# A change to a kernel

A Trainium2 kernel in raw Bass. Each change is traced through the code before it is run; then its result is given, and at the end why.

## The inputs

From the reference program:

~~~python
D_MODEL = 1024
BATCH = 1
SEQ = 256
DEPTH = 2
GRID_W = 64
CTX_LEN = 256
N_MIXERS = 4
EPS = 1e-6
ROPE_THETA = 10000.0
Q_BLOCK = 128
FNET_GROUPS = 8
FNET_GROUP_DIM = D_MODEL // FNET_GROUPS
DIFF_HEAD_DIM = 64
DIFF_HEADS = D_MODEL // (2 * DIFF_HEAD_DIM)
HGRN_EXPAND = 128
HGRN_HEADS = D_MODEL // HGRN_EXPAND
HGRN_HEAD_V = D_MODEL // HGRN_HEADS
HGRN_FORGET_DIM = HGRN_HEADS * HGRN_EXPAND
HGRN_CHUNK = 64
GQA_HEAD_DIM = 128
GQA_Q_HEADS = D_MODEL // GQA_HEAD_DIM
GQA_KV_HEADS = 2
GQA_GROUP = GQA_Q_HEADS // GQA_KV_HEADS
D_FF = -(-8 * D_MODEL // (3 * 256)) * 256
N_FNET_LAYERS = len(range(0, DEPTH, N_MIXERS))
N_DIFF_LAYERS = len(range(1, DEPTH, N_MIXERS))
N_HGRN_LAYERS = len(range(2, DEPTH, N_MIXERS))
N_GQA_LAYERS = len(range(3, DEPTH, N_MIXERS))
DEPTH_2 = 1
D_MIX = D_MODEL
D_LRU = D_MIX // 2
LRU_HEADS = 8
LRU_HEAD_DIM = D_LRU // LRU_HEADS
CONV_WIDTH = 4
LRU_C = 8.0
D_GLA = D_MIX - D_LRU
GLA_HEADS = 4
GLA_DV = D_GLA // GLA_HEADS
TOP_K = 2
def setup_inputs(seed=0):
    out = dict(first_inputs(seed))
    for name, value in second_inputs(seed + 1).items():
        if name != "x":
            out[name + "_2"] = value
    return out
def setup_inputs(seed=0):
    import zlib
    import numpy as np
    out = dict(_drawn_inputs(seed))
    spreads = {}
    factors = {'diff_q_gain': 3.458,
     'diff_k_gain': 4.78,
     'lru_br_2': 18.485,
     'lru_bi_2': 3.961,
     'gla_ba_2': 8.0,
     'b_coarse_2': 8.0,
     'b_fine_2': 8.0,
     'diff_subln_gain': 2.671}
    for name, (base, spread) in spreads.items():
        noise = np.random.default_rng([zlib.crc32(name.encode()), seed]).standard_normal(out[name].shape)
        drawn = base * np.exp(spread * noise) if base else spread * noise
        out[name] = __import__('jax').numpy.asarray(drawn.astype(out[name].dtype))
    for name, factor in factors.items():
        out[name] = (out[name] * factor).astype(out[name].dtype)
    return out
~~~

## The kernel

This version passes the check below. Parts that the changes do not touch are left out, as marked.

~~~python
import math
from contextlib import ExitStack
import numpy as np
import concourse.bass as bass
from concourse import mybir
F32 = mybir.dt.float32
F32R = mybir.dt.float32r
I32 = mybir.dt.int32
U32 = mybir.dt.uint32
ALU = mybir.AluOpType
ACT = mybir.ActivationFunctionType
AX = mybir.AxisListType.X
P = 128
D = 1024
KC = 8
L = 256
L2 = 512
DFF = 2816
FC = DFF // P
# ... lines 20 to 25 stand in the diff
RING2 = 18
SMALL_SLOT, TMP_SLOT = 17, 16
SLOTS = 64
COLS = [("ada0", 48), ("ada1", 48), ("ada2", 48), ("ng", 32), ("fb", 8), ("gmix", 8), ("gffn", 8),
        ("gfin", 8), ("cw", 16), ("cb", 4), ("br", 4), ("bi", 4), ("lam", 4), ("gba", 2), ("gn", 1),
        ("sg", 1), ("cond0", 16), ("cond2", 8)]
CAT = {}
NCOL = 0
for _n, _k in COLS:
    CAT[_n] = (NCOL, NCOL + _k)
    NCOL += _k
CONS = [("ident", 128), ("ones", 128), ("causal", 128), ("iota", 8), ("slot", 64), ("tri", 128), ("sel", 8)]
KAT = {}
NCON = 0
for _n, _k in CONS:
    KAT[_n] = (NCON, NCON + _k)
    NCON += _k
NDFT = 768
ROPE = [("lamrow", 256), ("qgain", 256), ("kgain", 256), ("cosr", 128), ("sinr", 128)]
RAT = {}
NRO = 0
for _n, _k in ROPE:
    RAT[_n] = (NRO, NRO + _k)
    NRO += _k
ROWS = [("rbias", 36)]
WTAIL = [("wrt", KC * 36), ("wlr", KC * 16), ("wr", 512), ("wi", 512)]
SMALL = ROWS + WTAIL
SAT = {}
NSM = 0
for _n, _k in SMALL:
    SAT[_n] = (NSM, NSM + _k)
    NSM += _k
SETS = [(layer, s) for layer in range(3) for s in range(3)]
DIN = (0, 4, 1, 5, 2, 6, 3, 7, 8, 9, 10, 11)
WIN = (0, 1, 4, 5, 6, 7, 2, 3, 8, 9)
SPLIT = [("fnet", b) for b in range(4)]
for _l in range(2):
    SPLIT += [("fin", _l, b) for b in range(22)] + [("fout", _l, half, kb) for half in range(2) for kb in range(6)]
    if _l == 0:
        SPLIT += [("din", b) for b in DIN] + [("dout", b) for b in range(4)]
# ... lines 66 to 107 left out
class Signal:
    def __init__(self, sem, events):
        self.sem, self.value, self.count, self.total = sem, {}, 0, len(events)
# ... lines 111 to 115 left out
    def up(self, *name):
        self.count += 1
        assert self.value[name] == self.count, name
        return self.sem, 1
    def end(self):
        return self.sem, self.total
class Chain:
    def __init__(self, sem):
        self.sem, self.count = sem, 0
    def up(self):
        self.count += 1
        return self.sem, 1
    def now(self):
        return self.sem, self.count
def program(nc, wblk, cols_d, cons_d, small_d, wa2_d, xin_d, xnat_d, dft_d, rope_d, out_d):
    ctx = ExitStack()
    with ctx:
# ... lines 133 to 144 left out
        rst = sb("rst", [P, 2, L2])
        tmp = sb("tmp", [P, 4, L2])
        mod = sb("mod", [P, 3, 96])
        amod = sb("amod", [P, 80])
        pick = sb("pick", [P, 2, 32])
        tiny = sb("tiny", [P, 256])
# ... lines 151 to 164 left out
        xnat = own("xnat", [P, 4, D])
# ... lines 166 to 199 left out
        osp = own("outs", [P, 2, D], F32R)
# ... lines 201 to 206 left out
        h2 = [sb("h2hi", [P, 2, D], F32R), sb("h2lo", [P, 2, D], F32R)]
# ... lines 208 to 212 left out
        bank = [twin[i // 2][:, (i % 2) * 512:(i % 2 + 1) * 512] for i in range(8)]
# ... lines 214 to 242 left out
        eps = lcol[:, 60:61]
# ... lines 244 to 257 left out
        SUM_BANK = (None, 5, 3, 5, 3, 5, 4)
# ... lines 259 to 307 left out
        s_zero = signal("cleared", [("cact",), ("eps",), ("pick",), ("lx",), ("sT",)])
# ... lines 309 to 323 left out
        s_root = signal("roots", [(r,) for r in range(1, 7)])
# ... lines 325 to 435 left out
        xsq, xrec = tiny[:, 0:4], tiny[:, 4:8]
# ... lines 437 to 458 left out
        pbufs = [pbuf[:, 0, :, :], pbuf[:, 1, :, :], rst[:, :, :]]
# ... lines 460 to 463 left out
        mneg, esum, erec = tiny[:, 0:32], tiny[:, 32:64], tiny[:, 64:96]
        ratio, osq, oms, ofac = (tiny[:, 96 + 16 * i:112 + 16 * i] for i in range(4))
        usum, urec = tiny[:, 160:176], tiny[:, 176:192]
# ... lines 467 to 491 left out
        groot, gdiag = tiny[:, 0:8], part(mx, 10512 + 3 * L2, 8, P)
# ... lines 493 to 500 left out
        sTb = [rst[:, 0, :], rst[:, 1, :]]
# ... lines 502 to 511 left out
        sgb, hrow = rst[:, 0, :], rst[:, 1, :]
        hidT = xT[:, 4:8, L:L2].rearrange("p k (j n) -> p j k n", j=2)
        gslot = tiny[:, 200:202]
        A5 = NORM_A[5, 0]
        wsum, crow, rstd = rst[:, 1, 0:36], rst[:, 1, 64:100], rst[:, 1, 128:130]
        both = tiny.rearrange("p (t a) -> p t a", t=2)
        chosen = rst[:, 1, 192:256].rearrange("p (t g x) -> p t g x", t=2, g=4)
# ... lines 519 to 591 left out
        def pe_sums(e, r, cs=range(KC)):
            n = NORM_N[r]
            for c in cs:
# ... lines 595 to 598 left out
                t = e.matmul(bank[SUM_BANK[r]][:, 0:n], ones, NORM_SQ[r][:, c, 0:n], start=c == 0, stop=c == KC - 1)
            if cs[-1] == KC - 1:
                t.then_inc(*s_sum.up(r))
        def pe(e):
# ... lines 603 to 1157 left out
            e.wait_ge(*s_root.at(5))
# ... lines 1159 to 1171 left out
            with e.Else():
                s_sum.count -= 1
# ... lines 1174 to 1293 left out
        def pe_dense(e):
            s_rel.count = 0
            r_gxp.count = 2
# ... lines 1297 to 1301 left out
            e.matmul(bank[7][:, 0:L], ones, rst[:, 0, 0:L], start=True, stop=True).then_inc(*d_bc.up("bc"))
# ... lines 1303 to 1325 left out
            def up(p):
                for i in range(2):
                    x = 2 * p + i
                    e.wait_ge(*d_selv.at(x))
                    e.wait_ge(*d_cta.at("comb"))
                    if p:
                        e.wait_ge(*d_hid.at(2 * p - 2, 3))
                    e.matmul(bank[4 + i][:, 0:L], selb[0:NE, :], combT[0:NE, :], start=True, stop=True).then_inc(*d_selp.up(x))
                all_tokens(p, "eg")
                all_tokens(p, "eu")
# ... lines 1336 to 1342 left out
                        if tag in LAST:
                            e.wait_ge(s_upper[LAST.index(tag)], 16)
                        for q in range(4):
                            for k in range(4):
                                if q == 0 and half == 0:
                                    e.wait_ge(*d_hw.at(x, k))
                                t = e.matmul(acc(4 * half + q), w[:, k, q * P:(q + 1) * P], hide[:, p % 2, i, k, :],
                                             start=p == 0 and i == 0 and q % 2 == 0 and k == 0, stop=p == NP - 1 and i == 1 and k == 3,
                                             skip_group_check=True)
                        t.then_inc(*s_rel.up(*tag))
            for p in range(NP + 1):
                if p < NP:
                    up(p)
                if p >= 1:
                    down(p - 1)
        own_a = Chain(sem("act_own"))
        def act(e):
            at = [0]
            def split(upto):
                while at[0] < min(upto, 4 * len(SPLIT)):
                    m, h = divmod(at[0], 4)
                    at[0] += 1
                    w, hi, _ = quarter(m, h)
                    if h == 0:
                        e.wait_ge(*landed(SPLIT[m]))
                        if m >= 2:
                            e.wait_ge(*s_wmm.at("done", m - 2))
                    e.activation(hi, w, ACT.Copy).then_inc(*s_hi.up(m, h))
            def arow_of(i):
                e.wait_ge(*s_adam.at("rows", i))
                if i:
                    e.wait_ge(*s_adat.at(i - 1))
                e.activation(arow[:, :], bank[7][:, :], ACT.Copy).then_inc(*s_arow.up(i))
            def square(r, c, ready):
                n = NORM_N[r]
                ready(c)
                e.activation(NORM_SQ[r][:, c, 0:n], xT[:, c, 0:n], ACT.Square).then_inc(*s_sqa.up(r, c))
            def squares(r, ready, cs):
                for c in cs:
                    square(r, c, ready)
# ... lines 1383 to 1389 stand in the diff
                for c in range(KC):
                    for s, (a, b) in enumerate(NORM_STREAMS[r]):
                        if c == 0:
                            e.wait_ge(*modulated(layer, s, chunk6))
                        e.wait_ge(*s_ny.at(r, c, s))
                        e.activation(dst[:, c, a:b], NORM_SQ[r][:, c, a:b], ACT.Identity, bias=modcol(layer, s, chunk6, c)).then_inc(*s_nh.up(r, c, s))
            e.dma_start(cols[:, :], cols_d).then_inc(s_cols, 16)
            e.dma_start(dft[:, :], dft_d).then_inc(s_dft, 16)
            e.dma_start(cons[:, :], cons_d).then_inc(s_cons, 16)
            e.wait_ge(*s_zero.at("cact"))
            e.wait_ge(s_cols, 16)
            e.activation(cact[:, 0, :, 0:2], col("cond0", 0, 16).rearrange("p (k s) -> p k s", s=2), ACT.Silu).then_inc(*s_cond.up("c0"))
            e.activation(cact[:, 1, :, 0:1], col("cond2", 0, 8).rearrange("p (k s) -> p k s", s=1), ACT.Silu).then_inc(*s_cond.up("c2"))
            for t in range(4):
                e.wait_ge(s_tile[t], 16)
                e.activation(zflat[:, t * D:(t + 1) * D], xnat[:, t, :], ACT.Square, accum_out=xsq[:, t:t + 1]).then_inc(*s_xsum.up(t))
            e.wait_ge(*s_zero.at("eps"))
            e.wait_ge(*s_xsum.end())
            e.activation(xsq, xsq, ACT.Sqrt, bias=eps, scale=1.0 / D).then_inc(*s_xroot.up(0))
            split(4)
            arow_of(0)
            def keep_sines(c):
                e.wait_ge(*s_d2.at(c))
                if c >= 2:
                    e.wait_ge(*s_d2s.at(c - 2))
                e.activation(qsum[:, c % 2, :, :], sines(c), ACT.Copy).then_inc(*s_d2q.up(c))
            def high_fnet(c):
                e.wait_ge(*s_d2s.at(c))
                e.activation(yh[:, c, :], fsum[:, c % 2, :, :].rearrange("p s n -> p (s n)"), ACT.Copy).then_inc(*s_d2h.up(c))
            def scale_spectrum(c):
                e.wait_ge(*s_d1.at(c))
                for s in range(2):
                    t = e.activation(Z[:, c, s, :], bank[FIRST[c]][:, s * L:(s + 1) * L], ACT.Copy, scale=NORM_A[0, s][:, c:c + 1])
                t.then_inc(*s_za.up(c))
            e.wait_ge(*s_a0.at(0))
            scale_spectrum(0)
            scale_spectrum(2)
            for c in range(KC):
                keep_sines(c)
                if c < 2:
                    scale_spectrum(4 + 2 * c)
                if c:
                    high_fnet(c - 1)
            high_fnet(KC - 1)
            for c in range(KC):
                if c % 2 == 0:
                    split(4 * (c // 2 + 2))
                e.wait_ge(*s_wmm.at("fnet", c // 2, c % 2))
                if c >= 4:
                    e.wait_ge(*s_fnx.at(c - 4, 1))
                e.activation(tmp[:, c % 4, :], fnet_bank(c)[:, :], ACT.Identity, bias=col("fb", c)).then_inc(*s_fna.up(c))
                if c == 0:
                    arow_of(1)
                if c == 6:
                    arow_of(2)
                if c >= 4:
                    for a in {4: (0,), 5: (2,), 6: (), 7: (4, 6)}[c]:
                        square(1, a, lambda a: e.wait_ge(*s_fnx.at(a, 1)))
            def ffn(layer, ready, after_norm, after_fin, after_block):
                n = FN[layer]
                nsp = NSP[layer]
                hid, hsp, sil = FHID[layer], FHSP[layer], FSIL[layer]
                def high_pair(half, k):
                    e.wait_ge(*s_hid.at(layer, k))
                    before = k - nsp if k >= nsp else FC - 1 - (FC - 1 - k) % nsp
                    if k >= nsp:
                        e.wait_ge(*s_wmm.at("fout", layer, half, before))
                    elif half and before < FC - 1:
                        e.wait_ge(*s_wmm.at("fout", layer, 0, before))
                    elif half:
                        e.wait_ge(*s_wmm.at("fend", layer, 0, 3))
# ... lines 1461 to 1466 stand in the diff
                after_norm()
                for bp in range(11):
                    for what in range(2):
                        split(4 * (BLK["fin", layer, 2 * bp + what] + 2))
                        for m in range(2):
                            if what == 0:
                                e.wait_ge(*s_wmm.at("fin", layer, 2 * bp, m))
                                if bp:
                                    e.wait_ge(*s_hid.at(layer, 2 * bp - 2 + m))
                                e.activation(sil[:, m, 0:n], bank[(4 * bp + m) % 6][:, 0:n], ACT.Silu).then_inc(*s_sil.up(layer, bp, m))
                        if (bp, what) == (10, 0):
                            for k in range(nsp):
                                high_pair(0, k)
                        after_fin(2 * bp + what)
                for half in range(2):
                    pairs_done = 0 if half else nsp
                    for kb in range(6):
                        kn = 4 if kb < 5 else 2
                        m = BLK["fout", layer, half, kb]
                        for kk in range(kn):
                            while pairs_done < min(FC, 4 * kb + kk + nsp):
                                high_pair(half, pairs_done)
                                pairs_done += 1
                            split(4 * (m + 1) + (kk + 1) * (4 // kn))
                        after_block(6 * half + kb)
            def early2(j):
                if j == 2:
                    arow_of(5)
                    e.dma_start(rope, rope_d).then_inc(s_rope_in, 16)
                if j in (8, 9):
                    a = 2 * (j - 8)
                    e.wait_ge(*s_hpl.at(0, 1, a))
                    square(2, a, lambda c: e.wait_ge(*s_fx.at(0, c, 1)))
            ffn(0, None, lambda: None,
# ... lines 1501 to 1506 stand in the diff
            high(2)
            def keep_unit(u):
                what, b, pr = UNITS[u]
                dst = (qT if what == "q" else kT)[:, 2 * b:2 * b + 2, pr * L:(pr + 1) * L]
                e.wait_ge(*s_ut.at(u))
                e.activation(dst, unit_turned(u)[:, :].rearrange("p (h n) -> p h n", h=2), ACT.Copy).then_inc(*s_uk.up(u))
            for u in range(12):
                if UNITS[u][2] == 0 and u > 1:
                    split(4 * (BLK[unit_block(u)] + 2))
                if u == 10:
                    arow_of(6)
                e.wait_ge(*s_wmm.at(*unit_block(u), UNITS[u][2]))
                if u in (0, 2):
                    split(4 * (BLK["din", DIN[2 + u // 2]] + 1))
                e.activation(usq, bank[u % 4][:, :], ACT.Square).then_inc(*s_usq.up(u))
                e.wait_ge(*s_uss.at(u))
                e.activation(usum[:, 8 * (u % 2):8 * (u % 2) + 8], usum[:, 8 * (u % 2):8 * (u % 2) + 8], ACT.Sqrt, bias=eps,
                             scale=1.0 / 64).then_inc(*s_uroot.up(u))
                if u == 3:
                    keep_unit(0)
                if u >= 3:
                    keep_unit(u - 2)
            def exps(j):
                e.wait_ge(*s_smax.at(j))
                if j >= 3:
                    e.wait_ge(*s_ptr.at(j - 3))
                for c in range(2):
                    t = e.activation(pbufs[j % 3][:, c, :], score_bank(j)[:, c * L2:(c + 1) * L2], ACT.Exp, bias=mneg[:, 2 * j + c:2 * j + c + 1],
                                     accum_out=esum[:, 2 * j + c:2 * j + c + 1])
                t.then_inc(*s_sexp.up(j))
            def keep_tiles(i):
                b, pr = i // 2, i % 2
                e.wait_ge(*s_wmm.at("din", 8 + b, pr))
                if b >= 2:
                    e.wait_ge(*s_val.at(4 * b - 5))
                e.activation(vt[:, b % 2, 2 * pr:2 * pr + 2, :], bank[i % 2][:, :].rearrange("p (m n) -> p m n", m=2), ACT.Copy).then_inc(*s_vk.up(i))
            def keep_values(j):
                src = bank[7][:, (j % 2) * P:(j % 2 + 1) * P]
                e.wait_ge(*s_val.at(j))
                e.activation(oq[:, j, :], src, ACT.Copy)
                e.activation(diag_sq, src, ACT.Square, accum_out=osq[:, j:j + 1]).then_inc(*s_o.up(j))
            def root_values(i):
                e.wait_ge(*s_osum.at(i))
                e.activation(oms[:, 8 * i:8 * i + 8], oms[:, 8 * i:8 * i + 8], ACT.Sqrt, bias=eps, scale=1.0 / P).then_inc(*s_oroot.up(i))
            def high_values(h):
                e.wait_ge(*s_ot.at(h))
                e.activation(high_low(h)[0], turned_bank(h), ACT.Copy, scale=sgc).then_inc(*s_oh.up(h))
            for i in range(20):
                if i % 4 == 0 and i < 16:
                    split(4 * (BLK["din", 8 + i // 4] + 2))
                if i == 0:
                    keep_unit(10)
                    e.wait_ge(*s_lam.at("sum"))
                    e.activation(lcol[:, 2:4], lcol[:, 0:2], ACT.Exp).then_inc(*s_lexp.up("exp"))
# ... lines 1561 to 1571 left out
                if i == 1:
                    keep_unit(11)
                if i >= 4:
                    keep_values(i - 4)
                if i == 12:
                    root_values(0)
            root_values(1)
            for h in range(4, KC):
                high_values(h)
            for b in range(4):
                split(4 * (BLK["dout", b] + 2))
                if b:
                    square(3, 2 * b - 2, lambda c: e.wait_ge(*s_ax.at(c)))
            def early4(j):
                if j in (8, 9):
                    a = 2 * (j - 8)
                    if a == 0:
                        e.wait_ge(*s_hpl.at(1, 1, 3))
                    square(4, a, lambda c: e.wait_ge(*s_fx.at(1, c, 0)))
            ffn(1, lambda c: e.wait_ge(*s_ax.at(c)), lambda: None, lambda p: arow_of(7) if p == 8 else None, early4)
            def project(n):
                b = WIN[n]
                if n < 9:
                    split(4 * (BLK["win", b] + 2))
                ps = bank[n % 3][:, :].rearrange("p (m n) -> p m n", m=2)
                e.wait_ge(*s_wmm.at("win", b))
                if b < 2:
                    e.activation(lx[:, 2 * b:2 * b + 2, 3:3 + L], ps, ACT.Copy)
                    for m in range(2):
                        c = 2 * b + m
                        t = e.activation(xc[:, c, :], ps[:, m, :], ACT.Identity, bias=col("cb", c), scale=col("cw", 12 + c))
                elif b < 4:
                    t = e.activation(ly_[:, 2 * b - 4:2 * b - 2, :], ps, ACT.Gelu_apprx_tanh)
                elif b == 4:
                    t = e.activation(gq[:, :, :], ps, ACT.Copy, scale=0.125)
                elif b == 5:
                    t = e.activation(gk[:, :, :], ps, ACT.Copy)
                elif b < 8:
                    t = e.activation(gv[:, :, (b - 6) * 256:(b - 5) * 256], ps, ACT.Copy)
                else:
# ... lines 1612 to 1617 stand in the diff
            e.wait_ge(*s_xv.at("lam"))
            e.activation(se, se, ACT.Exp).then_inc(*own_a.up())
            e.wait_ge(*own_a.now())
            e.activation(o_, se, ACT.Ln, bias=1.0).then_inc(*s_xa.up("lam"))
            e.wait_ge(*s_zero.at("lx"))
            project(0)
            e.wait_ge(*s_xp.at("z"))
            for m in range(2):
                z = bank[3][:, m * L:(m + 1) * L]
                e.activation(gw_[:, m * L:(m + 1) * L], z, ACT.Relu, bias=lcol[:, 8 + m:9 + m], scale=-1.0 / 16)
                t = e.activation(gs[:, m * L:(m + 1) * L], z, ACT.Abs, bias=col("gba", m))
            t.then_inc(*own_a.up())
            e.wait_ge(*own_a.now())
            e.activation(ge, gs, ACT.Exp, scale=-1.0).then_inc(*own_a.up())
            e.wait_ge(*own_a.now())
            e.activation(gs, ge, ACT.Ln, bias=1.0).then_inc(*s_xa.up("ge"))
            project(1)
            project(2)
            project(3)
            e.wait_ge(*s_xv.at("gb"))
            for m in range(8):
                t = e.activation(ge[:, m * 64:(m + 1) * 64], gb[:, m * 64:(m + 1) * 64], ACT.Exp, bias=gb[:, m * 64 + 63:m * 64 + 64], scale=-1.0)
            t.then_inc(*s_xa.up("e3"))
            e.activation(gs, gb, ACT.Exp).then_inc(*s_xa.up("e1"))
            e.activation(gw_, gb, ACT.Exp, scale=-1.0).then_inc(*s_xa.up("e2"))
            e.activation(dec, bl[:, :, 63], ACT.Exp).then_inc(*s_xa.up("e4"))
            project(4)
            arow_of(8)
            for wname, bname, dst in (("wr", "br", lr_), ("wi", "bi", li_)):
                for c2 in range(2):
                    e.wait_ge(*s_xp.at(wname, c2))
                    for m in range(2):
                        c = 2 * c2 + m
                        t = e.activation(dst[:, c, :], bank[4 + c2][:, m * L:(m + 1) * L], ACT.Sigmoid, bias=col(bname, c))
                    t.then_inc(*s_xa.up(wname, c2))
            project(5)
            e.wait_ge(*s_xp.at("ket"))
            e.activation(ket, bank[3][:, :], ACT.Copy).then_inc(*s_xa.up("ket"))
            e.wait_ge(*s_xv.at("la"))
            e.activation(fw0, fla, ACT.Tanh, scale=-1.0).then_inc(*s_xa.up("th"))
            e.activation(fw1, fla, ACT.Exp, scale=2.0).then_inc(*s_xa.up("a2"))
            e.activation(flr, fla, ACT.Exp).then_inc(*s_xa.up("a"))
# ... lines 1660 to 1662 left out
            e.activation(fw1, fw1, ACT.Sqrt).then_inc(*s_xa.up("root"))
# ... lines 1664 to 1673 left out
            e.activation(groot, bank[6][:, 0:64].rearrange("p (j x) -> p x j", x=8)[:, 0, :], ACT.Sqrt, bias=eps, scale=1.0 / P).then_inc(*s_xa.up("groot"))
# ... lines 1675 to 1679 left out
            e.activation(tiny[:, 204:205], eps, ACT.Sqrt)
            def scaled(c):
                e.wait_ge(*s_mxx.at(c))
                e.activation(zM[:, c, :], xT[:, c, 0:L], ACT.Copy, scale=A5[:, c:c + 1]).then_inc(*s_z.up(c))
# ... lines 1684 to 1692 left out
            e.activation(rstd, bank[5][:, 128:144].rearrange("p (t x) -> p x t", x=8)[:, 0, :], ACT.Sqrt, bias=eps, scale=1.0 / D).then_inc(*s_root.up(5))
            e.wait_ge(*s_a5.at("rstd"))
            for t2, q in TURN:
                e.wait_ge(*s_htr.at(t2, q))
                src, r = bank[TURN_BANK[t2, q]][:, :], slice(q * 512, (q + 1) * 512)
                e.activation(h2[0][:, t2, r], src, ACT.Copy, scale=rstd[:, t2:t2 + 1]).then_inc(*s_hth.up(t2, q))
            for t2 in range(2):
                o = 128 * t2
                e.wait_ge(*s_rv.at("m1", t2))
                e.activation(tiny[:, o + 48:o + 52], tiny[:, o:o + 4], ACT.Exp, bias=tiny[:, o + 38:o + 39],
                             accum_out=tiny[:, o + 52:o + 53]).then_inc(*s_gexp.up(t2))
            for t2 in range(2):
                o = 128 * t2
                e.wait_ge(*s_rv.at("d", t2))
                e.activation(tiny[:, o + 93:o + 94], tiny[:, o + 92:o + 93], ACT.Exp).then_inc(*s_texp.up(t2))
            act_gathered(e, 0, 1)
            act_gathered(e, 0, 3)
            e.wait_ge(*s_rv.at("flag"))
            over = e.value_load(flag[0:1, 0:1], min_val=0, max_val=1)
            def last_squares(cs):
                squares(6, lambda c: e.wait_ge(*s_fin.at(c)), cs)
            with e.If(over == 0):
                act_routed(e, last_squares)
                last_squares(range(3, KC))
                root(6)
            with e.Else():
                s_sqa.count -= KC
                s_root.count -= 1
                act_dense(e)
                last_squares(range(KC))
                root(6)
        def act_gathered(e, q, j):
            e.wait_ge(*r_gxp.at(q, j))
            for i, dst, src, shift in gathered_chunks(q, j):
                t = e.activation(dst, src, ACT.Identity, bias=shift)
            t.then_inc(*r_gxa.up(q, j))
        def act_routed(e, last_squares):
            for p in range(NP + 1):
                q = p // 2
                if p < NP:
                    e.wait_ge(*s_rel.at("eg", 2 * p + 1, 1))
                    if p:
                        e.wait_ge(*r_hid.at(p - 1))
                    e.activation(sgb, bank[4][:, :], ACT.Silu).then_inc(*r_sil.up(p))
                    e.wait_ge(*r_trp.at(p))
                    if p >= 2:
# ... lines 1739 to 1745 stand in the diff
                        if p == NP and half:
                            last_squares(range(3))
                        e.wait_ge(*s_rel.at("ed", 2 * p - 1, half))
                        if p >= 2:
                            e.wait_ge(*r_sc.at(p - 2, half))
                        e.activation(osp[:, 0, half * 512:(half + 1) * 512], bank[6 + half][:, :], ACT.Copy,
                                     scale=gslot[:, (p - 1) % 2:(p - 1) % 2 + 1]).then_inc(*r_oh.up(p - 1, half))
                if q < 7:
                    act_gathered(e, q + 1, 2 * (p % 2) + 1)
        def act_dense(e):
            for c in range(KC):
                e.wait_ge(*d_hy.at(c))
                e.activation(hM[:, c, :], hM[:, c, :], ACT.Identity, bias=modcol(2, 0, 3, c)).then_inc(*d_hm.up(c))
            e.wait_ge(*d_ct.at(1))
            e.activation(combT[0:NE, :], bank[4][0:NE, 0:L], ACT.Copy).then_inc(*d_cta.up("comb"))
            for p in range(NP):
                for i in range(2):
                    x = 2 * p + i
                    e.wait_ge(*d_selp.at(x))
                    if p:
                        e.wait_ge(*d_hw.at(x - 2, 3))
                    e.activation(wbc[:, i, :], bank[4 + i][:, 0:L], ACT.Copy).then_inc(*d_wbc.up(x))
                for i in range(2):
                    x = 2 * p + i
                    e.wait_ge(*s_rel.at("eg", 2 * p + 1, 1))
                    for f in range(4):
                        if p:
                            e.wait_ge(*d_hid.at(x - 2, f))
                        e.activation(sg[:, i, f, :], bank[4 + 2 * i + f // 2][:, (f % 2) * L:(f % 2 + 1) * L], ACT.Silu).then_inc(*d_sil.up(x, f))
        def pool(e):
            e.memset(cact[:, :, :, :], 0.0).then_inc(*s_zero.up("cact"))
            e.memset(eps, EPS).then_inc(*s_zero.up("eps"))
            e.memset(pick[:, 0, 0:1], 1.0)
            e.memset(pick[:, 0, 1:32], 0.0)
            e.memset(pick[:, 1, 0:1], 0.0)
            e.memset(pick[:, 1, 1:2], 1.0)
            e.memset(pick[:, 1, 2:32], 0.0).then_inc(*s_zero.up("pick"))
            at = [0]
            def split(upto):
                while at[0] < min(upto, len(SPLIT)):
# ... lines 1786 to 1837 left out
            e.memset(rst[:, :, :], 0.0).then_inc(*s_zero.up("sT"))
# ... lines 1839 to 1857 left out
        own_v = Chain(sem("dve_own"))
        def dve(e):
# ... lines 1860 to 1870 left out
                e.wait_ge(*s_adat.at(n))
                pv = turned_rows(n)[:, 0:32].rearrange("p (j g s) -> p s g j", j=4, g=4)
                for s in range(1 if layer == 2 else 2):
                    o = s * 48 + half * 16
                    e.tensor_tensor(mod[:, layer, o:o + 16].rearrange("p (g j) -> p g j", g=4), pv[:, s, :, :],
                                    col(f"ada{layer}", half * 16, 16).rearrange("p (g j) -> p g j", g=4), ALU.add).then_inc(*s_mod.up(n, s))
            def weigh(p, s):
                n, k = 3 + p // 8, p % 8
                tag = ("ada", 1, p // 8, k)
                w, c = block_of(tag), cact[:, 0, k, s:s + 1]
                if s == 0:
                    e.wait_ge(*landed(tag))
                    if k:
                        e.wait_ge(*s_adv.at(n, k - 1))
                    elif n > 3:
                        e.wait_ge(*s_adam.at("sum", n - 1))
                if k == 0:
                    t = e.tensor_scalar(ada_sums[s], w, c, None, ALU.mult)
                else:
                    t = e.scalar_tensor_tensor(ada_sums[s], w, c, ada_sums[s], ALU.mult, ALU.add)
                if s:
                    t.then_inc(*s_adv.up(n, k))
            def square(r, c, ready):
                n = NORM_N[r]
                ready(c)
                e.tensor_tensor(NORM_SQ[r][:, c, 0:n], xT[:, c, 0:n], xT[:, c, 0:n], ALU.mult).then_inc(*s_sqv.up(r, c))
            def squares(r, ready, cs):
                for c in cs:
                    square(r, c, ready)
            def gains(r):
                layer, chunk6 = NORM_MOD[r]
                name, o = NORM_GAIN[r]
                for s in range(len(NORM_STREAMS[r])):
                    e.wait_ge(*modulated(layer, s, chunk6 + 1))
                    m = mod[:, layer, s * 48 + chunk6 * 8 + 8:s * 48 + chunk6 * 8 + 16]
                    t = e.scalar_tensor_tensor(NORM_A[r, s], m, 1.0, col(name, o, 8), ALU.add, ALU.mult)
                    if r:
                        t.then_inc(*own_v.up())
                if r == 0:
# ... lines 1910 to 1918 stand in the diff
                    hi, lo = NORM_DST[r]
                    for s, (a, b) in enumerate(NORM_STREAMS[r]):
                        e.wait_ge(*s_nh.at(r, c, s))
                        e.scalar_tensor_tensor(lo[:, c, a:b], NORM_SQ[r][:, c, a:b], modcol(layer, s, chunk6, c), hi[:, c, a:b].bitcast(F32),
                                               ALU.add, ALU.subtract).then_inc(*s_nl.up(r, c, s))
                for c in range(KC):
                    for s, (a, b) in enumerate(NORM_STREAMS[r]):
                        y = (hM if r == 6 else NORM_SQ[r])[:, c, a:b]
                        e.scalar_tensor_tensor(y, xT[:, c, a:b], NORM_A[r, s][:, c:c + 1], rst[:, 0, a:b], ALU.mult, ALU.mult).then_inc(*s_ny.up(r, c, s))
                    if pair and c:
                        low(c - 1)
                if pair:
                    low(KC - 1)
            e.wait_ge(s_cols, 16)
            e.wait_ge(s_dft, 16)
            e.wait_ge(*s_xroot.at(0))
            e.reciprocal(xrec, xsq).then_inc(*own_v.up())
            e.wait_ge(*own_v.now())
            for t in range(4):
                e.tensor_scalar(fs[:, t, :], fbase[:, t % 2, :], xrec[:, t:t + 1], None, ALU.mult).then_inc(*s_fs.up(t))
            split(4)
            mods(0)
            gains(0)
            def join(c):
                out, p, q = fsum[:, c % 2, :, :], cosines(c), qsum[:, c % 2, :, :]
                e.wait_ge(*s_d2q.at(c))
                if c >= 2:
                    e.wait_ge(*s_d2l.at(c - 2))
                e.tensor_copy(out[:, :, 0:129:128], p[:, :, 0:129:128])
                e.tensor_tensor(out[:, :, 1:128], p[:, :, 1:128], q, ALU.subtract)
                e.tensor_tensor(out[:, :, 129:256], p[:, :, 1:128][:, :, ::-1], q[:, :, ::-1], ALU.add).then_inc(*s_d2s.up(c))
            def scale_spectrum(c):
                e.wait_ge(*s_d1.at(c))
                for s in range(2):
                    t = e.tensor_scalar(Z[:, c, s, :], bank[FIRST[c]][:, s * L:(s + 1) * L], NORM_A[0, s][:, c:c + 1], None, ALU.mult)
                t.then_inc(*s_zv.up(c))
            def shift_spectrum(c):
                if c % 2:
                    e.wait_ge(*s_zv.at(c))
# ... lines 1958 to 2054 left out
            e.tensor_tensor(tiny[:, 0:64], lr[:, 0, :], lr[:, 1, :], ALU.mult).then_inc(*own_v.up())
            e.tensor_tensor(tiny[:, 64:128], lr[:, 2, :], lr[:, 3, :], ALU.mult).then_inc(*own_v.up())
            e.wait_ge(*own_v.now())
            e.tensor_reduce(lcol[:, 0:2], tiny[:, 0:128].rearrange("p (a b) -> p a b", a=2), AX, ALU.add).then_inc(*s_lam.up("sum"))
            e.tensor_scalar(sgc, col("sg"), 1.0 - LAM_INIT, None, ALU.mult).then_inc(*s_lam.up("sg"))
            def norm_unit(u):
# ... lines 2061 to 2066 left out
                e.reciprocal(rs, ss).then_inc(*own_v.up())
                if u >= 2:
                    e.wait_ge(*s_uz.at(u - 2))
                e.wait_ge(*own_v.now())
# ... lines 2071 to 2098 left out
            def probabilities(j):
                p0, p1 = pbufs[j % 3][:, 0, :], pbufs[j % 3][:, 1, :]
                e.wait_ge(*s_sexp.at(j))
                e.reciprocal(erec[:, 2 * j:2 * j + 2], esum[:, 2 * j:2 * j + 2]).then_inc(*own_v.up())
                e.wait_ge(*own_v.now())
                e.scalar_tensor_tensor(ratio[:, j:j + 1], esum[:, 2 * j:2 * j + 1], erec[:, 2 * j + 1:2 * j + 2], nlam, ALU.mult, ALU.mult).then_inc(*own_v.up())
                e.wait_ge(*own_v.now())
# ... lines 2106 to 2113 left out
            def sum_values(i):
# ... lines 2115 to 2117 left out
                e.wait_ge(*own_v.now())
                e.tensor_tensor(oms[:, r], oms[:, r], osq[:, r], ALU.mult).then_inc(*s_osum.up(i))
            def scale_values(i):
                r = slice(8 * i, 8 * i + 8)
                e.wait_ge(*s_oroot.at(i))
                e.reciprocal(ofac[:, r], oms[:, r]).then_inc(*own_v.up())
                e.wait_ge(*own_v.now())
# ... lines 2125 to 2127 left out
                e.wait_ge(*own_v.now())
# ... lines 2129 to 2174 left out
            def conv(i):
                e.wait_ge(*s_xa.at("in", i))
                e.wait_ge(*s_zero.at("lx"))
                for c in (2 * i, 2 * i + 1):
                    for k in range(3):
                        if k:
                            e.wait_ge(*own_v.now())
# ... lines 2182 to 2193 left out
            e.wait_ge(*own_v.now())
# ... lines 2195 to 2202 left out
            e.wait_ge(*own_v.now())
# ... lines 2204 to 2212 left out
            e.wait_ge(*own_v.now())
# ... lines 2214 to 2244 left out
            e.wait_ge(*own_v.now())
# ... lines 2246 to 2267 left out
            e.reciprocal(groot, groot).then_inc(*own_v.up())
            e.wait_ge(*own_v.now())
# ... lines 2270 to 2277 left out
            def gated(pr):
                v2 = mix[:, 4 + 2 * pr:6 + 2 * pr, :]
                e.wait_ge(*own_v.now())
# ... lines 2281 to 2292 left out
            def router_constants():
# ... lines 2294 to 2297 left out
                for c in range(1, KC):
                    e.wait_ge(*own_v.now())
# ... lines 2300 to 2306 left out
            for b in range(4):
# ... lines 2308 to 2310 left out
                if b == 3:
# ... lines 2312 to 2314 left out
                    e.wait_ge(*own_v.now())
# ... lines 2316 to 2325 left out
                if b:
                    e.wait_ge(*own_v.now())
                    e.tensor_tensor(sq5[:, 0:2, :], sq5[:, 0:2, :], sq5[:, 2 * b:2 * b + 2, :], ALU.add).then_inc(*own_v.up())
                if b == 2:
                    e.wait_ge(*own_v.now())
# ... lines 2331 to 2333 left out
            e.wait_ge(*s_root.at(5))
            e.reciprocal(rstd, rstd).then_inc(*s_a5.up("rstd"))
            def col_of(t2, a, n=1):
                return tiny[:, 128 * t2 + a:128 * t2 + a + n]
# ... lines 2338 to 2355 left out
            def own(t):
                t.then_inc(*own_v.up())
                e.wait_ge(*own_v.now())
            def first_max(vals, n, m, eq, ix, oh):
# ... lines 2360 to 2362 left out
                e.wait_ge(*own_v.now())
# ... lines 2364 to 2369 left out
            e.wait_ge(*own_v.now())
# ... lines 2371 to 2373 left out
            own(e.tensor_reduce(cols_of(56, 8), chosen.rearrange("p t g x -> p t x g"), AX, ALU.add))
            first_max(56, 8, 64, 66, 65, 74)
            own(e.scalar_tensor_tensor(cols_of(56, 8), cols_of(74, 8), -3.0e38, cols_of(56, 8), ALU.mult, ALU.add))
            first_max(56, 8, 82, 66, 65, 84)
            own(e.tensor_tensor(cols_of(108, 8), cols_of(74, 8), cols_of(84, 8), ALU.add))
            e.wait_ge(*s_htr.end())
            e.tensor_tensor(grouped(asg), in_group(108), by_group(44), ALU.mult).then_inc(*s_rv.up("asg", 0))
            e.tensor_tensor(cols_of(92), cols_of(82), cols_of(64), ALU.subtract).then_inc(*s_rv.up("d", 0))
            tokens_low(0)
            e.wait_ge(*s_rank.at("rank"))
            e.scalar_tensor_tensor(rk, bank[5][:, 0:64].rearrange("p (t e) -> p t e", t=2), 1.0, asg, ALU.add, ALU.mult).then_inc(*s_rv.up("rk"))
            e.wait_ge(*s_rv.at("rk"))
            dve_select(e, 0)
            e.wait_ge(*s_rank.at("counts"))
            own(e.tensor_reduce(lcol[:, 61:62], bank[0][:, 0:NE], AX, ALU.max))
            e.tensor_scalar(lcol[:, 62:63], lcol[:, 61:62], float(SLOTS), None, ALU.is_gt).then_inc(*own_v.up())
            e.wait_ge(*own_v.now())
            e.tensor_copy(flag[:, :], lcol[:, 62:63]).then_inc(*s_rv.up("flag"))
            tokens_low(1, (0,))
            dve_gathered(e, 0, 0)
            tokens_low(1, (1,))
            dve_gathered(e, 0, 2)
            e.wait_ge(*s_texp.at(1))
            e.wait_ge(*s_gexp.at(1))
            own(e.tensor_scalar(cols_of(94), cols_of(93), 1.0, None, ALU.add))
            own(e.tensor_tensor(cols_of(94), cols_of(94), cols_of(52), ALU.mult))
            for t in range(2):
                own(e.reciprocal(col_of(t, 95), col_of(t, 94)))
            own(e.tensor_tensor(cols_of(96), cols_of(95), cols_of(93), ALU.mult))
            own(e.tensor_tensor(cols_of(100, 8), cols_of(74, 8), wide(95, 8), ALU.mult))
            own(e.tensor_tensor(cols_of(116, 8), cols_of(84, 8), wide(96, 8), ALU.mult))
            own(e.tensor_tensor(cols_of(100, 8), cols_of(100, 8), cols_of(116, 8), ALU.add))
            e.tensor_tensor(grouped(comb), in_group(100), by_group(44), ALU.mult).then_inc(*s_rv.up("comb", 0))
            e.wait_ge(*s_rv.at("comb", 1))
            over = e.value_load(flag[0:1, 0:1], min_val=0, max_val=1)
            def added_last(c):
                e.scalar_tensor_tensor(xT[:, c, 0:L], acc(c), modcol(2, 0, 5, c), xT[:, c, 0:L], ALU.mult, ALU.add).then_inc(*s_fin.up(c))
            with e.If(over == 0):
                dve_routed(e, added_last)
                normed(6)
# ... lines 2414 to 2420 stand in the diff
                    added_last(c)
                normed(6)
        def dve_select(e, q):
            if q >= 2:
                e.wait_ge(*r_gxp.at(q - 2, 2))
            for t2 in range(2):
                for i in range(4):
                    t = e.tensor_scalar(Gs[:, q % 2, t2, 64 * i:64 * i + 64], slot_row, rk[:, t2, 4 * q + i:4 * q + i + 1], None, ALU.is_equal)
                if q == 0:
                    t.then_inc(*r_sel.up(0, t2))
            if q:
                t.then_inc(*r_sel.up(q))
        def dve_gathered(e, q, j):
            e.wait_ge(*r_gxp.at(q, j))
            for i, dst, src, shift in gathered_chunks(q, j):
                t = e.tensor_scalar(dst, src, shift, None, ALU.add)
            t.then_inc(*r_gxv.up(q, j))
        def dve_routed(e, added_last):
            def slot_weights(p):
                if p >= 2:
                    e.wait_ge(*r_spp.at(p - 2))
                for t2 in range(2):
                    for i in range(2):
                        x = 2 * p + i
                        t = e.tensor_scalar(Gw[:, p % 2, t2, 64 * i:64 * i + 64], slot_row, rk[:, t2, x:x + 1], comb[:, t2, x:x + 1],
                                            ALU.is_equal, ALU.mult)
                t.then_inc(*r_gw.up(p))
            slot_weights(0)
            for p in range(NP + 1):
                q = p // 2
                if p < NP:
                    if p % 2 == 0 and q < 7:
                        dve_select(e, q + 1)
                    e.wait_ge(*r_sil.at(p))
                    e.wait_ge(*s_rel.at("eu", 2 * p + 1, 1))
                    if p:
                        e.wait_ge(*r_trp.at(p - 1))
                    e.tensor_tensor(hrow, sgb, bank[5][:, :], ALU.mult).then_inc(*r_hid.up(p))
                    e.wait_ge(*r_spp.at(p))
# ... lines 2460 to 2484 left out
        def dve_dense(e):
            for t2 in range(2):
                t = e.tensor_scalar(rst[:, 0, t2 * P:(t2 + 1) * P], ident, rstd[:, t2:t2 + 1], None, ALU.mult)
# ... lines 2488 to 2555 left out
def kernel(**inputs):
# ... lines 2557 to 2560 left out
    shapes = {"wblk": (NBLK, P, BW), "cols": (P, NCOL), "cons": (P, NCON), "small": (P, NSM), "wa2": (16, 256),
              "xin": (P, KC, L2), "xnat": (P, 4, D), "dft": (P, NDFT), "rope": (P, NRO)}
# ... lines 2563 to 2637 left out
    xnat = tokens.reshape(4, P, D).transpose(1, 0, 2)
# ... lines 2639 to 2642 left out
    return np.ascontiguousarray(got.transpose(2, 1, 0).reshape(1, L, D))
~~~

## The check

Each version is built for the chip and then run in the instruction-level simulator with its race detector on. The run must end, and the outputs must be finite and agree with the reference within bounds. A version can fail by a data race, a semaphore race, a deadlock, NaN or inf, wrong values, a read of memory that it has not written, or a refusal by the build. The simulator fills memory that was never written with NaN and refuses most reads of bytes that still belong to an earlier tile.

## Change 1, to the kernel above

~~~diff
--- before.py
+++ after.py
@@ -20,6 +20,7 @@
 NE = 32
 NP = NE // 2
 EPS = 1e-6
+LN_EXP = "natural_log_exp_and_others"
 LAM_INIT = 0.8 - 0.6 * math.exp(-0.3 * 1)
 BW = 2048
 RING = 4
@@ -1383,7 +1384,9 @@
             def root(r):
                 n = NORM_N[r]
                 e.wait_ge(*s_sum.at(r))
-                e.activation(rst[:, 0, 0:n], bank[SUM_BANK[r]][:, 0:n], ACT.Sqrt, bias=eps, scale=1.0 / D).then_inc(*s_root.up(r))
+                e.activation(rst[:, 0, 0:n], bank[SUM_BANK[r]][:, 0:n], ACT.Ln, bias=eps, scale=1.0 / D).then_inc(*own_a.up())
+                e.wait_ge(*own_a.now())
+                e.activation(rst[:, 0, 0:n], rst[:, 0, 0:n], ACT.Exp, scale=-0.5).then_inc(*s_root.up(r))
             def high(r):
                 layer, chunk6 = NORM_MOD[r]
                 dst = NORM_DST[r] if r == 5 else NORM_DST[r][0]
@@ -1461,6 +1464,7 @@
                     e.activation(hsp[:, k % nsp, 0, 0:n], hid[:, k, 0:n], ACT.Copy).then_inc(*s_hph.up(layer, half, k))
                 if layer:
                     squares(3, ready, (6,))
+                e.preload_act_table_set(LN_EXP)
                 split(4 * (BLK["fin", layer, 1] + 1))
                 root(2 * layer + 1)
                 high(2 * layer + 1)
@@ -1501,6 +1505,7 @@
                 lambda p: arow_of(2 + p // 8) if p in (8, 16) else None, early2)
             split(4 * (BLK["din", DIN[0]] + 1))
             e.wait_ge(*s_wmm.at("fend", 0, 1, 3))
+            e.preload_act_table_set(LN_EXP)
             squares(2, lambda c: e.wait_ge(*s_fx.at(0, c, 1)), (4, 6))
             split(4 * (BLK["din", DIN[1]] + 1))
             root(2)
@@ -1612,6 +1617,7 @@
                     t = e.activation(gg[:, 2 * b - 16:2 * b - 14, :], ps, ACT.Silu)
                 t.then_inc(*s_xa.up("in", b))
             e.activation(wls[:, 0, :], sml("wlr"), ACT.Copy).then_inc(*s_xa.up("wlh"))
+            e.preload_act_table_set(LN_EXP)
             squares(4, lambda c: e.wait_ge(*s_fx.at(1, c, 0)), (4, 6))
             root(4)
             high(4)
@@ -1739,7 +1745,7 @@
                         e.wait_ge(*s_rel.at("ed", 2 * p - 3, 1))
                     e.activation(hidT[:, p % 2, :, :], bank[4][:, :].rearrange("p (k n) -> p k n", k=4), ACT.Copy).then_inc(*r_hidT.up(p))
                     if p == NP - 1:
-                        e.activation(tiny[:, 204:205], eps, ACT.Sqrt)
+                        e.preload_act_table_set(LN_EXP)
                 if 1 <= p <= NP:
                     e.wait_ge(*r_gs.at(p - 1))
                     for half in range(2):
@@ -1910,9 +1916,8 @@
                     t.then_inc(*s_a0.up(0))
             def normed(r):
                 n = NORM_N[r]
+                e.wait_ge(*own_v.now())
                 e.wait_ge(*s_root.at(r))
-                e.reciprocal(rst[:, 0, 0:n], rst[:, 0, 0:n]).then_inc(*own_v.up())
-                e.wait_ge(*own_v.now())
                 pair = 1 <= r < 5
                 def low(c):
                     layer, chunk6 = NORM_MOD[r]
@@ -2414,7 +2419,6 @@
             with e.Else():
                 s_fin.count -= KC
                 s_ny.count -= KC
-                own_v.count -= 1
                 dve_dense(e)
                 e.wait_ge(*s_rel.end())
                 for c in range(KC):
~~~

### Trace

1. The hunks in order.
 - Constant `LN_EXP` is added, a string.
 - `root(r)`: one Sqrt becomes Ln from `bank[SUM_BANK[r]]` into `rst[:, 0, 0:n]`, an `own_a` increment and wait, then Exp in place with scale -0.5, signalling `s_root`.
 - `preload_act_table_set(LN_EXP)` is added before root(1)/root(3), root(2) and root(4).
 - In `act_routed` at p = NP-1, a dummy Sqrt into `tiny[:, 204:205]` becomes a preload.
 - `normed(r)`: the reciprocal on `rst` and its `own_v.up()` go; `own_v.now()` is waited before `s_root`.
 - The DVE Else loses `own_v.count -= 1`.

2. Arithmetic. Is the value used by `normed` the same? Before, it was 1/sqrt(sum/D + eps), in two instructions. Now exp(-0.5·ln(sum/D + eps)). A mean square of 4 gives ln 1.386, times -0.5 is -0.693, exp 0.5, which equals 1/sqrt(4). The argument is at least 1e-6, so Ln is finite. The Trainium skill's ScalarE page gives exp a measured error of up to 165 ULP, about 2e-5 relative, a common factor over a token's channels. Ln's error is not stated there. No large deviation follows.

3. Other readers of the reciprocal's input. Does anyone still expect a square root in `rst` row 0? `root` is called for 1 to 4 (`2 * layer + 1`, 2, 4) and 6. Norm 5 keeps its own line, `e.activation(rstd, ... ACT.Sqrt ...).then_inc(*s_root.up(5))`, with `e.reciprocal(rstd, rstd)` on DVE. The printed consumer of row 0 after a root is `normed`'s `rst[:, 0, a:b]` multiply, which wants the inverse.

4. Ordering inside ACT. Ln writes `rst`, Exp reads it next. Same-engine visibility comes from `.then_inc(*own_a.up())` and `e.wait_ge(*own_a.now())`. With count n before the call, the increment leads to n+1 and the wait asks n+1. The printed `own_a` increments are all by ACT and each is followed by a wait, as at `se` and `ge`, so no other engine's increment can meet it. The PSUM bank is read by Ln, before the later `s_root` increment, so a writer waiting on `s_root` is still safe.

5. Ordering on DVE. `normed` reads `NORM_A`, written by `gains` with `own_v.up()` for r > 0; `own_v.now()` covers these. `rst` is covered by `s_root` on Exp. DVE no longer writes `rst`, so a later writer need only follow its reads, the `s_ny` multiplies; `high` has ACT wait for every `s_ny` in norms 1 to 4 before it can write `rst` again. Pool's memset of `rst` has its waits in left-out lines; Exp finishes before those multiplies, so anything ordered after them is ordered after Exp.

6. Tables. Ln and Exp share `natural_log_exp_and_others`, per the skill's activation page, and that page says a load is normally placed before an activation that needs one. Between the last routed Silu (p = 15) and root(6) only Copy and Square are printed. The builder method's handling is not printed. Removing the write to `tiny[:, 204:205]` takes away no read: `gslot` is columns 200 and 201.

7. The two branches. DVE: the If's `normed(6)` formerly added one to `own_v.count`, undone by the removed line; now it adds none, so dropping the decrement balances. ACT: `root(6)` is traced in both branches. Let `own_a.count` be n before the If. The If's call makes n+1. The Else rolls back `s_sqa.count -= KC` and `s_root.count -= 1`, and not `own_a`; its `root(6)` makes n+2 and waits for n+2. When the Else runs, the hardware semaphore has n, plus Ln's one: n+1. That wait never ends.

8. Is the Else taken? `flag` is max count `is_gt` 64. The shortlist is one group of four, then two of eight experts: 256·2/32 = 16 per expert on average. Overflow asks four times the mean on one expert. `b_coarse_2` and `b_fine_2` are scaled by 8, but their base sizes are not printed. When the If runs, n+1 is awaited and reached.

9. Weighing. A dormant hang sits in the overflow branch, met only with more than 64 tokens on an expert. The routed branch is sound: its riskiest new access is Exp's in-place read of `rst`, closed by the `own_a` wait. The forecast is a pass, with a deadlock as the alternative if the inputs overflow.

Verdict before the run: it passes the check (chance of passing: 74 in 100).

### Result

The version passed the check.

## Why change 1 passed

A near version failed with a data race:

~~~text
RaceCondition: Single-core race (core 0)
READ(amod) without proper synchronization with prior op WRITE(amod) which is DVE instruction #94, but this READ is only synchronized with DVE instructions through #93.
Prior Instruction I-3282 : DVE TensorScalarPtr wait:S[modulation]>=5 out=[dt.float32@amod_set+16:[[80, 128], [1, 8]]] in=[dt.float32@mod_set+32:[[288, 128], [1, 8]], 1, dt.float32@cols_set+152:[[268, 128], [1, 8]]] op0=AluOpType.add reverse0=False op1=AluOpType.mult reverse1=False apply_transpose=False is_tensor_scalar_addr=False is_scalar_tensor_tensor=True is_tensor_tensor_scan=False negate_second_output=False  update:S[dve_own]++1
[cut]
~~~

From that version to this one:

~~~diff
--- before.py
+++ after.py
@@ -1917,4 +1917,5 @@
             def normed(r):
                 n = NORM_N[r]
+                e.wait_ge(*own_v.now())
                 e.wait_ge(*s_root.at(r))
                 pair = 1 <= r < 5
~~~

The weakest place is `normed`. Deleting the reciprocal also deletes its `own_v.up()` and the `e.wait_ge(*own_v.now())` after it. That wait did two jobs: it ordered the reciprocal's result in `rst`, and it ordered the `NORM_A` values that `gains` writes with `own_v.up()` for r > 0. In norm 1, `s_root`, raised by ACT's Exp, covers `rst` but not those `gains` writes.

This version keeps the wait, now ahead of `s_root`. It asks for the newest `own_v` count, so the `gains` writes have finished before `NORM_A[r, s][:, c:c + 1]` is read as a scalar.

The near version lacked only that line. Its message names as prior write a DVE TensorScalarPtr into `amod`, add then mult, waiting on `modulation`, updating `dve_own`: the form of the `gains` line. The read was ordered through #93, the write was #94. The reading instruction is cut; likely it is the multiply in `normed`.

The rule comes from the message, and the Trainium skill's VectorE page agrees: the DRAIN does not make a same-engine read-after-write safe. In the kernel before the change, the wait after the reciprocal protected the same read.

In `root`, the `own_a` increment and wait order Ln before Exp's in-place read.

On a chip. No chip run of this version is shown, and a pass in the simulator leaves that open.

The trace in hindsight. The forecast was right. Step 5 decided it, naming `gains` and the `own_v.now()` wait that covers `NORM_A`. One sentence of step 5 is too wide: "DVE no longer writes `rst`" holds only of `normed`, since DVE still writes `hrow` and `rstd`, which lie in `rst`, and `dve_dense` writes row 0. The pass settles step 2's accuracy doubt for these inputs, and step 6's about the builder accepting `preload_act_table_set`.

The fault that step 7 names is in the passing version: Else rolls back `s_sqa` and `s_root` but not `own_a`, so its `root(6)` would wait for n+2 where the semaphore reaches n+1. The pass suggests the branch was not taken; the Else was likely not run. Step 8's mean of 16 is plain arithmetic; whether one expert passes 64 it could not settle, since the input sizes are not printed. Step 5's ordering of Pool's memset rested on left-out lines.

To carry over. When an instruction is removed together with its completion wait on a shared counting semaphore, list every earlier write on that semaphore which the wait also ordered, and find what orders each one now.
